# A change to a kernel

A Trainium2 kernel in raw Bass for eight cores. Each change is traced through the code before it is run; then its result is given, and at the end why.

## The inputs

From the reference program:

~~~python
D_MODEL = 1024
BATCH = 8
SEQ = 2048
DEPTH = 2
DEC_BATCH = 128
DEC_SEQ = 8
PAST_LEN = 16384
PAGE_SIZE = 128
N_EVEN = (DEPTH + 1) // 2
N_ODD = DEPTH // 2
D_POOL = D_MODEL // 2
POOL_WINDOWS = (2, 4, 8, 16)
N_POOL_GROUPS = len(POOL_WINDOWS)
POOL_GROUP = D_POOL // N_POOL_GROUPS
POOL_BUF = max(POOL_WINDOWS) - 1
D_SCONV = D_MODEL // 2
CONV_W = 3
CONV_BUF = CONV_W - 1
D_PROJ0 = D_POOL + 3 * D_SCONV
D_MIX0 = D_POOL + D_SCONV
D_GATE = D_MODEL
CHUNK = 128
N_SG_HEADS = 8
SG_HEAD = D_GATE // N_SG_HEADS
D_FF = 2816
N_MOD = 6
EPS = 1e-6
kernel_name = "hybrid_pool_sconv_sgmlp_convffn_step"
def setup_inputs(seed: int = 0) -> dict:
    key = jax.random.key(seed)
    ks = jax.random.split(key, 32)
    n = lambda k, s, sc=1.0: jax.random.normal(k, s, jnp.float32) * sc
    return {
        "x_prompt": n(ks[0], (BATCH, SEQ, D_MODEL)),
        "x_sample": n(ks[1], (DEC_BATCH, DEC_SEQ, D_MODEL)),
        "state_pool": n(ks[2], (N_EVEN, DEC_BATCH, POOL_BUF, D_POOL)),
        "state_sconv": n(ks[3], (N_EVEN, DEC_BATCH, CONV_BUF, D_SCONV)),
        "state_ffn": n(ks[4], (DEPTH, DEC_BATCH, CONV_BUF, 2 * D_FF)),
        "c_prompt": n(ks[5], (BATCH, D_MODEL)),
        "c_sample": n(ks[6], (DEC_BATCH, D_MODEL)),
        "norm_mix": 1.0 + n(ks[7], (DEPTH, D_MODEL), 0.02),
        "norm_ffn": 1.0 + n(ks[8], (DEPTH, D_MODEL), 0.02),
        "w_ada": n(ks[9], (DEPTH, D_MODEL, N_MOD * D_MODEL), 0.3 * D_MODEL ** -0.5),
        "b_ada": n(ks[10], (DEPTH, N_MOD * D_MODEL), 0.02),
        "w_in0": n(ks[11], (N_EVEN, D_MODEL, D_PROJ0), D_MODEL ** -0.5),
        "w_pool": n(ks[12], (N_EVEN, N_POOL_GROUPS, POOL_GROUP, POOL_GROUP), POOL_GROUP ** -0.5),
        "s_pool": 1.0 + n(ks[13], (N_EVEN, D_POOL), 0.05),
        "sconv_w": n(ks[14], (N_EVEN, CONV_W, D_SCONV), CONV_W ** -0.5),
        "sconv_b": n(ks[15], (N_EVEN, D_SCONV), 0.02),
        "w_out0": n(ks[16], (N_EVEN, D_MIX0, D_MODEL), D_MIX0 ** -0.5),
        "w_uv1": n(ks[17], (N_ODD, D_MODEL, 2 * D_GATE), D_MODEL ** -0.5),
        "g_v1": 1.0 + n(ks[18], (N_ODD, D_GATE), 0.02),
        "w_s1": n(ks[19], (N_ODD, N_SG_HEADS, CHUNK, CHUNK), CHUNK ** -0.5),
        "b_s1": 1.0 + n(ks[20], (N_ODD, N_SG_HEADS, CHUNK), 0.02),
        "w_out1": n(ks[21], (N_ODD, D_GATE, D_MODEL), D_GATE ** -0.5),
        "ffn_up": n(ks[22], (DEPTH, D_MODEL, 2 * D_FF), D_MODEL ** -0.5),
        "ffn_conv_w": n(ks[23], (DEPTH, CONV_W, 2 * D_FF), CONV_W ** -0.5),
        "ffn_conv_b": n(ks[24], (DEPTH, 2 * D_FF), 0.02),
        "ffn_down": n(ks[25], (DEPTH, D_FF, D_MODEL), D_FF ** -0.5),
        "norm_final": 1.0 + n(ks[26], (D_MODEL,), 0.02),
    }
~~~

## The kernel

This version passes the check below. Parts that the changes do not touch are left out, as marked.

~~~python
import numpy as np
from contextlib import ExitStack
import concourse.bass as bass
import concourse.mybir as mybir
from concourse.bass_utils import run_bass_kernel_spmd
F32 = mybir.dt.float32
BF16 = mybir.dt.bfloat16
AF = mybir.ActivationFunctionType
ALU = mybir.AluOpType
NCORES = 8
D = 1024
SEQ = 2048
# ... lines 13 to 19 stand in the diff
EW = 1188
P_NM, P_NF, P_NFIN, P_BADA, P_SPOOL, P_SCW, P_SCB, P_FCW, P_FCB = 0, 16, 32, 40, 136, 140, 152, 156, 420
NPAR = 508
class _Op:
    __slots__ = ("eng", "fn", "deps", "lidx", "sig", "val", "dma", "lane", "gen", "need", "phase", "nmm")
class Sched:
    ENGS = ("pe", "act", "dve", "pool", "sp")
    CE = ("pe", "act", "dve", "pool")
    def __init__(self, nlanes):
        self.ops = []
        self.eng_ops = {e: [] for e in self.ENGS}
# ... lines 31 to 37 left out
    def _expand(keys):
        out = []
        for k in keys:
            if isinstance(k, tuple) and k[0] == "scr" and len(k) == 2:
                out += [("scr", k[1], 0), ("scr", k[1], 1), ("scr", k[1], 2)]
            else:
                out.append(k)
        return out
    def add(self, eng, fn, reads=(), writes=(), dma=False):
        reads = self._expand(reads)
        writes = self._expand(writes)
        op = _Op()
        op.phase, op.nmm = self.phase, 1
        op.eng, op.fn, op.dma, op.sig, op.val = eng, fn, dma, False, None
        op.lidx = len(self.eng_ops[eng])
        deps = {}
        for k in reads:
            w = self.lw.get(k)
            if w is not None:
                deps[w] = True
        for k in writes:
            w = self.lw.get(k)
            if w is not None and w not in deps:
                deps[w] = False
            for r in self.rd.get(k, ()):
                if r not in deps:
                    deps[r] = False
        if dma:
            nl = self.nlanes[eng]
            i = self.dma_count[eng]
            self.dma_count[eng] += 1
            op.lane, op.gen = i % nl, i // nl
            prev = self.lane_last.get((eng, op.lane))
            if prev is not None:
                deps[prev] = True
            self.lane_last[(eng, op.lane)] = op
        op.deps = deps
        for k in reads:
            self.rd.setdefault(k, []).append(op)
        for k in writes:
            self.lw[k] = op
            self.rd[k] = []
        self.ops.append(op)
        self.eng_ops[eng].append(op)
        return op
    def resolve(self):
        waited = {e: {} for e in self.ENGS}
        for op in self.ops:
# ... lines 86 to 100 left out
            for key, y in best.items():
                if y.dma:
                    if waited[F].get(key, -1) >= y.gen:
                        continue
                    waited[F][key] = y.gen
                else:
                    if waited[F].get(key, -1) >= y.lidx:
# ... lines 108 to 118 left out
    def emit(self, block, handles, sems, lane_sems):
        names = {"pe": "tensor", "act": "scalar", "dve": "vector", "pool": "gpsimd", "sp": "sync"}
        for eng in self.ENGS:
            ops = self.eng_ops[eng]
            def body(e, ops=ops, eng=eng):
                for op in ops:
                    for y in op.need:
                        if y.dma:
                            e.wait_ge(lane_sems[(y.eng, y.lane)], 16 * (y.gen + 1))
                        else:
                            e.wait_ge(sems[y.eng], y.val)
                    ins = op.fn(e)
                    if op.dma:
                        ins.then_inc(lane_sems[(eng, op.lane)], 16)
                    elif op.sig:
                        ins.then_inc(sems[eng], 1)
# ... lines 135 to 137 left out
def build_program():
    nc = bass.Bass("TRN2", target_bir_lowering=False)
    def din(name, shape):
        return nc.dram_tensor(name, list(shape), F32, kind="ExternalInput").ap()
    def dout(name, shape):
        return nc.dram_tensor(name, list(shape), F32, kind="ExternalOutput").ap()
    xp_d = din("xp", [128, 8, SEQ])
    xs_d = din("xs", [128, 8, 128])
    ct_d = din("ct", [128, 8, 17])
# ... lines 147 to 162 left out
    yp_d = dout("yp", [128, 8, SEQ])
    ys_d = dout("ys", [128, 8, 128])
# ... lines 165 to 168 left out
    ofp_d = dout("o_ffn_p", [2, 128, NCH_FF, 2])
    ofs_d = dout("o_ffn_s", [2, 128, NCH_FF, 160])
    osg_d = dout("o_sgv", [128, D])
    es = ExitStack()
    def sb(name, shape, dt=F32):
        return es.enter_context(nc.sbuf_tensor(name, list(shape), dt))
    xa_t = sb("xa", [128, 8, 1152])
    xb_t = sb("xb", [128, 8, 1024])
    ha_t = sb("ha", [128, 8, 1152], BF16)
    hb_t = sb("hb", [128, 8, 1024], BF16)
    R_t = sb("R", [128, NR * RW], BF16)
# ... lines 180 to 189 stand in the diff
    id_t = sb("ident", [128, 128])
    nh_t = sb("nh", [128, 9])
    rs_t = sb("rs", [128, 9])
    rc_t = sb("rc", [128, 16])
    cpool_t = sb("cpool", [128, 4, 15])
    csc_t = sb("csc", [128, 4, 2])
    cffn_t = sb("cffn", [128, NCH_FF, 2])
    opp_t = sb("opp", [128, 4, 15])
    osp_t = sb("osp", [128, 4, 2])
    ffp_t = sb("ffp", [128, NCH_FF, 2])
    ssv_t = sb("ssv", [128, 9])
    rv_t = sb("rv", [128, 9])
    fix_t = sb("fix", [128, 16])
    PP = [es.enter_context(nc.psum_tensor(f"pp{i}", [128, 1024], F32)) for i in range(3)]
    pS = es.enter_context(nc.psum_tensor("pS", [128, 512], F32))
    pN = es.enter_context(nc.psum_tensor("pN", [128, 512], F32))
# ... lines 206 to 208 left out
    def add(eng, fn, reads=(), writes=(), dma=False):
        if mode["emit"]:
            return S.add(eng, fn, reads=reads, writes=writes, dma=dma)
        return None
    pctr = [0]
    def newpair():
        i = pctr[0] % 3
        pctr[0] += 1
        return i
    def PK(i, h=None):
        return [("pp", i, 0), ("pp", i, 1)] if h is None else [("pp", i, h)]
    SK, NK = ("pS",), ("pN",)
# ... lines 221 to 228 stand in the diff
    def EK(i, *parts):
        return [("E", i, p) for p in (parts or (0, 1, 2))]
    def YK(i, *parts):
        return [("Y", i, p) for p in (parts or (0, 1))]
    def esamp(i):
        return E[i][:, 1026:1186].rearrange("p (b w) -> p b w", w=10)
    def Ybf(i):
        return Y[i][:, :].bitcast(BF16)
    def par(c0, n=1):
        return par_t[:, c0:c0 + n]
    def v3(ap):
        return ap.rearrange("p (b s) -> p b s", s=8)
    def modp(c):
        return mod_t[:, c, 0:1]
    A_, B_ = Stream(), Stream()
    for st, i, x, h, w in ((A_, 0, xa_t, ha_t, 1152), (B_, 1, xb_t, hb_t, 1024)):
        st.i, st.x, st.h, st.w, st.samp = i, x, h, w, i == 0
        st.cw = 1184 if st.samp else 1024
    def xK(st, k, *tis):
        return [("x", st.i, k, t) for t in (tis or ((0, 1, 2) if st.samp else (0, 1)))]
    def hK(st, k, *tis):
        return [("h", st.i, k, t) for t in (tis or ((0, 1, 2) if st.samp else (0, 1)))]
    class WStream:
        def __init__(self):
            self.specs = []
            self.reset()
        def reset(self):
            self.i = 0
            self.issued = 0
# ... lines 258 to 263 stand in the diff
            if mode["pass"] == 1:
                self.specs.append(spec)
                return 0
            i = self.i
            self.i += 1
            assert self.specs[i] == spec, (self.specs[i], spec)
            if self.issued <= i:
                self.tick()
            assert self.issued > i, ("weight slots exhausted", spec)
            return self.slot_of[i]
        def free(self, s):
            if mode["emit"]:
                self.later.append(s)
        def tick(self):
            if not mode["emit"]:
                return
            for s in self.later:
# ... lines 281 to 287 stand in the diff
                self._issue(self.specs[self.issued], s)
                self.issued += 1
        def _issue(self, spec, s):
            kind = spec[0]
            n = 2048
            if kind == "ada":
                src = wada_d[spec[1], spec[2]]
            elif kind == "up":
                src = fup_d[spec[1], spec[2]]
            elif kind == "down":
                _, l, q, mp = spec
                n = (THIRD[q + 1] - THIRD[q]) * 256
                src = fdn_d[l, mp][:, THIRD[q] * 256: THIRD[q + 1] * 256]
# ... lines 301 to 303 left out
            else:
                src = {"in0": win0_d, "out0": wout0_d, "uv1": wuv1_d, "out1": wout1_d}[kind][spec[1]]
            add("pool", lambda e, s=s, src=src, n=n: e.dma_start(out=wsl[s][:, 0:n], in_=src),
                writes=[("w", s)], dma=True)
    W = WStream()
    def wap(s, k, mm):
        return wsl[s][:, k * 256 + mm * 128: k * 256 + mm * 128 + 128]
    def gemm(out_ap, okeys, terms, reads, treads=None, start=True, stop=True):
        n = len(terms)
        for i, (l, r) in enumerate(terms):
            rk = list(reads) + (list(treads[i]) if treads is not None else [])
            add("pe", lambda e, l=l, r=r, i=i: e.matmul(out_ap, lhsT=l, rhs=r, start=(start and i == 0),
                                                       stop=(stop and i == n - 1)), reads=rk, writes=okeys)
    def hterms(st, slot, mm, c0, n):
        return [(wap(slot, k, mm), st.h[:, k, c0:c0 + n]) for k in range(8)]
    def h_main(st, slot, mm, pr, tis=(0, 1)):
        for ti in tis:
            gemm(PP[pr][:, ti * 512:(ti + 1) * 512], PK(pr, ti), hterms(st, slot, mm, ti * 512, 512),
                 [("w", slot)], [hK(st, k, ti) for k in range(8)])
    def h_samp(st, slot, mm, c0=0):
        gemm(pS[:, c0:c0 + 128], [SK], hterms(st, slot, mm, 1024, 128), [("w", slot)],
             [hK(st, k, 2) for k in range(8)])
    def act(out, in_, func, reads, writes, **kw):
        add("act", lambda e: e.activation(out=out, in_=in_, func=func, **kw), reads=reads, writes=writes)
    def stt(out, in0, scalar, in1, op0, op1, reads, writes):
        add("dve", lambda e: e.scalar_tensor_tensor(out=out, in0=in0, scalar=scalar, in1=in1, op0=op0, op1=op1),
            reads=reads, writes=writes)
    def tt(out, in0, in1, op, reads, writes, eng="dve"):
        add(eng, lambda e: e.tensor_tensor(out=out, in0=in0, in1=in1, op=op), reads=reads, writes=writes)
    def pcopy(out, in_, reads, writes):
        add("pool", lambda e: e.tensor_copy(out=out, in_=in_), reads=reads, writes=writes)
    def pset(ap, v, writes):
        add("pool", lambda e: e.memset(ap, v), writes=writes)
    def load(out, in_, writes, reads=()):
        add("sp", lambda e: e.dma_start(out=out, in_=in_), reads=reads, writes=writes, dma=True)
    octr = [0]
    def store(out, in_, reads):
        octr[0] += 1
        add("sp", lambda e: e.dma_start(out=out, in_=in_), reads=reads, writes=[("out", octr[0])], dma=True)
    BG = {"early": [], "gens": [], "armed": True, "calls": {}, "subs": {}, "stage": None, "c": 0, "done": 0}
    def bg_stage(name, early, gens, armed):
        assert not BG["gens"] and not BG["early"]
        BG.update(stage=name, early=list(early), gens=list(gens), armed=False, c=0, done=0)
        if armed:
            bg_arm()
    def bg_sub():
        while BG["early"] or (BG["armed"] and BG["gens"]):
            q = BG["early"] or BG["gens"]
            try:
                next(q[0])
                if BG["armed"]:
                    BG["done"] += 1
                return True
            except StopIteration:
                q.pop(0)
        return False
    def pump():
        W.tick()
        if not BG["armed"]:
            bg_sub()
            return
        BG["c"] += 1
# ... lines 366 to 372 stand in the diff
    def bg_arm():
        BG["armed"] = True
    def bg_end():
        assert BG["armed"]
        while bg_sub():
            pass
        BG["calls"][BG["stage"]], BG["subs"][BG["stage"]] = BG["c"], BG["done"]
    def run(gen):
        for _ in gen:
            pass
    bgs_v = bg_t[:, 0:2, :].rearrange("p a b -> p (a b)").rearrange("p (k n) -> p k n", n=128)
    bgk01 = [("bg", 0), ("bg", 1)]
    def sq_main(st, ti, ks):
        off = ti * 512
        for k in ks:
            act(st.h[:, k, off:off + 512], st.x[:, k, off:off + 512], AF.Square, xK(st, k, ti), hK(st, k, ti),
                scale=1.0 / 32)
    def sq_samp(st):
        act(st.h[:, :, 1024:1152], st.x[:, :, 1024:1152], AF.Square, [("x", 0, k, 2) for k in range(8)],
            [("h", 0, k, 2) for k in range(8)], scale=1.0 / 32)
    def sums(st, ti):
        for tb in range(4 if ti < 2 else 1):
            c = ti * 512 + tb * 128
            gemm(pN[:, c // 128:c // 128 + 1], [NK],
                 [(st.h[:, k, c:c + 128], ones_bf[:, 0:1]) for k in range(8)], ["ones"],
                 [hK(st, k, ti) for k in range(8)])
    def rstd_pow(c0, n):
        add("dve", lambda e: e.tensor_scalar(out=rs_t[:, c0:c0 + n], in0=pN[:, c0:c0 + n], scalar1=1.0, scalar2=EPS,
                                             op0=ALU.mult, op1=ALU.add), reads=[NK], writes=[("rs", c0 // 4)])
        tt(rs_t[:, c0:c0 + n], rs_t[:, c0:c0 + n], nh_t[:, 0:n], ALU.pow, [("rs", c0 // 4), "nh"], [("rs", c0 // 4)],
           eng="pool")
    def bcast(ti):
        for tb in range(4 if ti < 2 else 1):
# ... lines 406 to 411 stand in the diff
        if ti < 2:
# ... lines 413 to 420 stand in the diff
                            hK(st, k, ti), bias=modp(sh + k))
# ... lines 422 to 429 stand in the diff
               bgk01 + [("mod", sc + k) for k in range(8)], bgk01)
            yield
# ... lines 432 to 437 stand in the diff
                yield
        if st.samp:
# ... lines 440 to 467 stand in the diff
        if not fst.get("open"):
# ... lines 469 to 499 stand in the diff
            for mm in range(2):
                c = (2 * i + mm) * 17
                gemm(pN[:, c:c + 17], [NK], [(wap(slot, k, mm), sc_t[:, k, :]) for k in range(8)],
                     [("w", slot), "sc"])
            W.free(slot)
        yield
        yield
        c = 2 * s
        ks = [("mod", c + a) for a in range(4)]
        tt(mod_t[:, c:c + 4, :], pN[:, 0:68].rearrange("p (j n) -> p j n", n=17),
           par(P_BADA + l * 48 + c, 4).unsqueeze(2).to_broadcast([128, 4, 17]), ALU.add, [NK, "par"], ks)
        for base, pb in ((8, P_NM), (32, P_NF)):
            if base <= c < base + 8:
                stt(mod_t[:, c:c + 4, :], mod_t[:, c:c + 4, :], 1.0,
                    par(pb + l * 8 + c - base, 4).unsqueeze(2).to_broadcast([128, 4, 17]), ALU.add, ALU.mult,
                    ks + ["par"], ks)
        yield
        yield
    def ada_gens(l, a, b):
        return [g_ada(l, s) for s in range(a, b, 2)]
    def residual(st, m, pr, gate):
        stt(st.x[:, m, 0:1024], PP[pr][:, :], modp(gate + m), st.x[:, m, 0:1024], ALU.mult, ALU.add,
            PK(pr) + xK(st, m, 0, 1) + [("mod", gate + m)], xK(st, m, 0, 1))
    def residual_samp(st, mp, gate):
        m = 2 * mp
        tt(tms_t[:, :, :, :], pS[:, 0:256].rearrange("p (m b s) -> p m b s", m=2, s=8),
           mod_t[:, gate + m:gate + m + 2, 1:17].unsqueeze(3).to_broadcast([128, 2, 16, 8]), ALU.mult,
           [SK, ("mod", gate + m), ("mod", gate + m + 1)], ["tms"])
        xv = st.x[:, m:m + 2, 1024:1152].rearrange("p m (b s) -> p m b s", s=8)
        ks = xK(st, m, 2) + xK(st, m + 1, 2)
        tt(xv, xv, tms_t[:, :, :, :], ALU.add, ["tms"] + ks, ks)
    class Unit:
        def __init__(self, st, spec, mp, rhs, rkeys, srhs, skeys, gate):
# ... lines 533 to 554 stand in the diff
        def dve(self):
# ... lines 556 to 569 stand in the diff
            spec = (kind, mp) if kind != "down" else ("down", l, q, mp)
            out.append(Unit(st, spec, mp, rhs, rk, sr, sk, gate))
        return out
    def flush():
        while Q:
            Q.pop(0).emit()
            pump()
        bg_arm()
    RSP = 8 * RW
    def rsp_f32(off_bytes, n):
        b = RSP * 2 + off_bytes
        return R_t[:, b // 2: b // 2 + 2 * n].bitcast(F32), RK(b, n * 4)
    def mixer0(st):
# ... lines 583 to 586 left out
        slots = {}
        wp = {}
        def P_pre(g):
            ei = g % 3
            if st.i == 0:
                pset(E[ei][:, 0:15], 0.0, EK(ei, 0, 1))
                a, k = exts[g % 2]
                load(ap3(a, 23), stp_d[:, g, :, :], k)
            else:
                pcopy(E[ei][:, 0:15], cpool_t[:, g, :], [("cpool", g)], EK(ei, 0, 1))
        def P_S1(g):
# ... lines 598 to 601 left out
            pr = newpair()
# ... lines 603 to 648 left out
        def P_S2b(g):
# ... lines 650 to 653 left out
            pr = newpair()
# ... lines 655 to 671 left out
        def C_S1(i):
            ei = (i + 1) % 2
            mm = i % 2
# ... lines 675 to 753 left out
    def mixer1_consts2():
# ... lines 755 to 759 left out
        for ap, k in ((wm_ap, WMK), (wb_ap, WBK)):
            add("pool", lambda e, ap=ap: e.affine_select(out=ap, in_=ap, pattern=[[0, 8], [1, 128]],
                                                         compare_op=ALU.is_ge, fill=0.0, base=0, channel_multiplier=-1),
                reads=k, writes=k)
# ... lines 764 to 767 left out
    def mixer1(st):
# ... lines 769 to 772 left out
        def V_S1(jb):
# ... lines 774 to 776 left out
            pr = newpair()
# ... lines 778 to 785 left out
        def V_S2(jb):
            add("dve", lambda e: e.tensor_scalar(out=rv_t[:, jb:jb + 1], in0=ssv_t[:, jb:jb + 1], scalar1=1.0 / D,
                                                 scalar2=EPS, op0=ALU.mult, op1=ALU.add),
                reads=[("ssv", jb)], writes=[("rv", jb)])
# ... lines 790 to 826 left out
        def Z_main(hd):
            pr = newpair()
# ... lines 829 to 839 left out
        def Z_samp(hd):
# ... lines 841 to 844 left out
            tt(vn4[:, hd, 1024:1152], pS[:, 0:128], Y[yi][:, 1024:1152], ALU.mult, [SK] + YK(yi, 1), vnk(hd, 8))
        su = None
        for hd in range(9):
            if hd < 8:
                yi = hd % 3
                if hd % 2 == 0:
                    su = W.get(("uv1", hd // 2))
                pr = newpair()
                h_main(st, su, hd % 2, pr, (0,))
            if hd == 0:
                V_S3(nblk - 1)
            if hd > 0 and st.samp:
                Z_samp(hd - 1)
            if hd < 8:
                h_main(st, su, hd % 2, pr, (1,))
                act(Y[yi][:, 0:1024], PP[pr][:, :], AF.Gelu_apprx_tanh, PK(pr), YK(yi, 0))
            pump()
            if hd > 0:
                Z_main(hd - 1)
            if hd < 8:
                if st.samp:
                    h_samp(st, su, hd % 2)
                    act(Y[yi][:, 1024:1152], pS[:, 0:128], AF.Gelu_apprx_tanh, [SK], YK(yi, 1))
                if hd % 2 == 1:
                    W.free(su)
            pump()
        rhs = [vn4[:, k, 0:1024] for k in range(8)]
        rk = [RK(k * 2304, 2048) for k in range(8)]
        sr = [vn4[:, k, 1024:1152] for k in range(8)]
        sk = [vnk(k, 8) for k in range(8)]
# ... lines 875 to 881 stand in the diff
            return j if c == 0 else 22 + j
        def pre(j, c):
            if j >= 22:
                return
            ei, cc = ub(j, c), cc_of(j, c)
            if st.i == 0:
                pset(E[ei][:, 0:2], 0.0, EK(ei, 0))
                load(E[ei][:, 1026:1186], stf_d[l][:, cc, :], EK(ei, 2))
            else:
                pcopy(E[ei][:, 0:2], cffn_t[:, cc, :], [("cffn", cc)], EK(ei, 0))
        def up(j, c, slot):
# ... lines 893 to 895 left out
            pr = newpair()
            if st.samp:
                h_samp(st, slot, c)
                act(esamp(ei)[:, :, 2:10], v3(pS[:, 0:128]), AF.Copy, [SK], EK(ei, 2))
                store(ofs_d[l][:, cc, :], E[ei][:, 1026:1186], EK(ei, 2))
            h_main(st, slot, c, pr)
            act(E[ei][:, 2:1026], PP[pr][:, :], AF.Copy, PK(pr), EK(ei, 1))
            act(Y[ei][:, 0:n], E[ei][:, 2:2 + n], AF.Identity, EK(ei) + ["par"], YK(ei), scale=par(wb + 2), bias=par(bb))
            t, tk = (cffn_t, "cffn") if st.i == 0 else (ffp_t, "ffp")
            pcopy(t[:, cc, :], E[ei][:, 1024:1026], EK(ei, 1), [(tk, cc)])
        def tap(j, c, tp):
            ei, cc = ub(j, c), cc_of(j, c)
            wb = P_FCW + (l * NCH_FF + cc) * 3
            stt(Y[ei][:, 0:n], E[ei][:, tp:tp + n], par(wb + tp), Y[ei][:, 0:n], ALU.mult, ALU.add,
                EK(ei) + YK(ei) + ["par"], YK(ei))
        def gelu(j):
            yi = ub(j, 0)
            act(Y[yi][:, 0:n], Y[yi][:, 0:n], AF.Gelu_apprx_tanh, YK(yi), YK(yi))
        def mult(j):
            yg, yv = ub(j, 0), ub(j, 1)
            s = slot_n(j)
            tt(Rslot(s, 0, n), Y[yg][:, 0:n], Y[yv][:, 0:n], ALU.mult, YK(yg) + YK(yv), slotK(s, 0, n))
        def third_units(q):
            return slot_units(st, "down", [slot_n(j) for j in range(THIRD[q], THIRD[q + 1])], 40, l, q)
        ncarry = len(Q)
# ... lines 921 to 926 stand in the diff
                tap(j - 1, 0, 0)
            pre(j, 0)
# ... lines 929 to 1001 stand in the diff
        load(xa_t[:, :, 1024:1152], xs_d[:, :, :], [("x", 0, k, 2) for k in range(8)])
        for g in range(2):
            a, k = rsp_f32((4864, 0)[g], 368)
            load(a.rearrange("p (b w) -> p b w", w=23), stp_d[:, g, :, :], k)
            pset(E[g][:, 0:15], 0.0, EK(g, 0, 1))
        for k in range(8):
            load(xa_t[:, k, 512:1024], xp_d[:, k, 512:1024], xK(A_, k, 1))
        pset(ones_bf[:, :], 1.0, ["ones"])
        pset(nh_t[:, :], -0.5, ["nh"])
        pset(id_t[:, :], 1.0, ["ident"])
        add("pool", lambda e: e.affine_select(out=id_t[:, :], in_=id_t[:, :], pattern=[[1, 128]], compare_op=ALU.is_ge,
                                              fill=0.0, base=0, channel_multiplier=-1), reads=["ident"], writes=["ident"])
        add("pool", lambda e: e.affine_select(out=id_t[:, :], in_=id_t[:, :], pattern=[[-1, 128]], compare_op=ALU.is_ge,
                                              fill=0.0, base=0, channel_multiplier=1), reads=["ident"], writes=["ident"])
        for t in range(15):
            pset(rc_t[:, t:t + 1], 1.0 / (t + 1), [("rc", t)])
    def program():
# ... lines 1019 to 1024 stand in the diff
        ada = ada_gens(0, 0, 8)
        for g in ada[:3]:
            run(g)
            W.tick()
# ... lines 1029 to 1057 stand in the diff
        ffn(B_, 0, 7)
        bg_end()
        bg_stage("m1A", [], norm_gens(B_, 0) + ada_gens(1, 20, 24), False)
        mixer1(A_)
        bg_end()
        bg_stage("m1B", [], norm_gens(A_, 1), False)
        mixer1(B_)
        bg_end()
        bg_stage("f1A", [], norm_gens(B_, 1), False)
        ffn(A_, 1, 8)
        bg_end()
        bg_stage("f1B", [], [g_final(A_)], False)
        ffn(B_, 1, 7, last=True)
    for p in range(3):
# ... lines 1072 to 1074 left out
        Q.clear()
        W.later = []
    out_keys = [k for k in S.lw if isinstance(k, tuple) and k[0] == "out"]
    S.add("sp", lambda e: None, reads=out_keys)
# ... lines 1079 to 1094 left out
def kernel(x_prompt, x_sample, state_pool, state_sconv, state_ffn, c_prompt, c_sample,
# ... lines 1096 to 1104 left out
    par = np.zeros((128, NPAR), f32)
# ... lines 1106 to 1135 left out
    for i in range(NCORES):
        sl = slice(16 * i, 16 * i + 16)
        xp = x_prompt[i].T.reshape(8, 128, SEQ).transpose(1, 0, 2)
        xs = x_sample[sl].reshape(128, D).T.reshape(8, 128, 128).transpose(1, 0, 2)
        c17 = np.concatenate([c_prompt[i:i + 1], c_sample[sl]], axis=0)
        ct = c17.T.reshape(8, 128, 17).transpose(1, 0, 2)
# ... lines 1142 to 1180 left out
~~~

## The check

Each version is built for the chip and then run in the instruction-level simulator with its race detector on. The run must end, and the outputs must be finite and agree with the reference within bounds. A version can fail by a data race, a semaphore race, a deadlock, NaN or inf, wrong values, a read of memory that it has not written, or a refusal by the build. The simulator fills memory that was never written with NaN and refuses most reads of bytes that still belong to an earlier tile.

## Change 1, to the kernel above

~~~diff
--- before.py
+++ after.py
@@ -13,7 +13,7 @@
 DFF = 2816
 NCH_FF = 44
 EPS = 1e-6
-NS_W = 8
+NS_W = 7
 THIRD = (0, 8, 15, 22)
 NR = 12
 RW = 1216
@@ -180,10 +180,10 @@
     E = [sb(f"E{i}", [128, EW]) for i in range(3)]
     Y = [sb(f"Y{i}", [128, EW]) for i in range(3)]
     bg_t = sb("bg", [128, 4, 512])
+    rstd_t = sb("rstd", [128, 1152])
     wsl = [sb(f"wsl{i}", [128, 2048], BF16) for i in range(NS_W)]
     tms_t = sb("tms", [128, 2, 16, 8])
     par_t = sb("par_t", [128, NPAR])
-    ct_t = sb("ct_t", [128, 8, 17])
     sc_t = sb("sc_t", [128, 8, 17], BF16)
     mod_t = sb("mod", [128, 48, 17])
     ones_bf = sb("ones_bf", [128, 128], BF16)
@@ -221,8 +221,14 @@
     def RK(b0, nb):
         return [("R", g) for g in range(b0 // 128, (b0 + nb + 127) // 128)]
     def slotK(s, c0=0, n=1184):
+        if s >= NR:
+            return [("hx", s)]
         return RK(s * RW * 2 + c0 * 2, n * 2)
+    ha_flat = ha_t[:, :, :].rearrange("p k n -> p (k n)")
     def Rslot(s, c0, n):
+        if s >= NR:
+            b0 = 6144 + (s - NR) * RW
+            return ha_flat[:, b0 + c0: b0 + c0 + n]
         return R_t[:, s * RW + c0: s * RW + c0 + n]
     def Rsamp(s):
         return R_t[:, s * RW + 1026: s * RW + 1186].rearrange("p (b w) -> p b w", w=10)[:, :, 0:8]
@@ -258,6 +264,7 @@
             self.busy = [None] * NS_W
             self.slot_of = {}
             self.later = []
+            self.limit = 10 ** 6
         def get(self, spec):
             if mode["pass"] == 0:
                 return 0
@@ -281,7 +288,7 @@
                 assert self.busy[s] is not None
                 self.busy[s] = None
             self.later = []
-            while self.issued < len(self.specs) and None in self.busy:
+            while self.issued < min(len(self.specs), self.limit) and None in self.busy:
                 s = self.busy.index(None)
                 self.busy[s] = self.issued
                 self.slot_of[self.issued] = s
@@ -366,7 +373,7 @@
         if mode["pass"] == 0:
             return
         n, c = BG["subs"][BG["stage"]], BG["calls"][BG["stage"]]
-        target = -(-n * BG["c"] // max(1, c - 1))
+        target = -(-n * BG["c"] * 10 // max(1, 9 * c))
         while BG["done"] < target:
             if not bg_sub():
                 break
@@ -406,6 +413,11 @@
             c = ti * 4 + tb
             gemm(pN[:, tb * 128:(tb + 1) * 128], [NK], [(rs_t[:, c:c + 1].to_broadcast([128, 128]), id_t[:, :])],
                  [("rs", 0), ("rs", 1), ("rs", 2), "ident"])
+    def rcopy(ti):
+        n = 512 if ti < 2 else 128
+        act(rstd_t[:, ti * 512:ti * 512 + n], pN[:, 0:n], AF.Copy, [NK], [("rstd", ti)])
+    def rst(ti):
+        return rstd_t[:, ti * 512:ti * 512 + (512 if ti < 2 else 128)]
     def g_apply(st, ti, which):
         sh, sc = (0, 8) if which == 0 else (24, 32)
         off = ti * 512
@@ -413,8 +425,8 @@
             for k0 in range(0, 10, 2):
                 if k0 < 8:
                     for k in (k0, k0 + 1):
-                        stt(bg_t[:, k % 4, :], st.x[:, k, off:off + 512], modp(sc + k), pN[:, 0:512], ALU.mult, ALU.mult,
-                            xK(st, k, ti) + [NK, ("mod", sc + k)], [("bg", k % 4)])
+                        stt(bg_t[:, k % 4, :], st.x[:, k, off:off + 512], modp(sc + k), rst(ti), ALU.mult, ALU.mult,
+                            xK(st, k, ti) + [("rstd", ti), ("mod", sc + k)], [("bg", k % 4)])
                 if k0 >= 2:
                     for k in (k0 - 2, k0 - 1):
                         act(st.h[:, k, off:off + 512], bg_t[:, k % 4, :], AF.Identity, [("bg", k % 4), ("mod", sh + k)],
@@ -422,8 +434,8 @@
                 if k0 < 8:
                     yield
         else:
-            tt(bgs_v, st.x[:, :, 1024:1152], pN[:, 0:128].unsqueeze(1).to_broadcast([128, 8, 128]), ALU.mult,
-               [("x", 0, k, 2) for k in range(8)] + [NK], bgk01)
+            tt(bgs_v, st.x[:, :, 1024:1152], rst(2).unsqueeze(1).to_broadcast([128, 8, 128]), ALU.mult,
+               [("x", 0, k, 2) for k in range(8)] + [("rstd", 2)], bgk01)
             b4 = bgs_v.rearrange("p k (b s) -> p k b s", s=8)
             h4 = st.h[:, :, 1024:1152].rearrange("p k (b s) -> p k b s", s=8)
             tt(b4, b4, mod_t[:, sc:sc + 8, 1:17].unsqueeze(3).to_broadcast([128, 8, 16, 8]), ALU.mult,
@@ -432,6 +444,7 @@
             tt(h4, b4, mod_t[:, sh:sh + 8, 1:17].unsqueeze(3).to_broadcast([128, 8, 16, 8]), ALU.add,
                bgk01 + [("mod", sh + k) for k in range(8)], [("h", 0, k, 2) for k in range(8)])
     def g_stats(st):
+        nt = 3 if st.samp else 2
         for ti in range(2):
             for k0 in (0, 4):
                 sq_main(st, ti, range(k0, k0 + 4))
@@ -440,28 +453,44 @@
             sq_samp(st)
             yield
         yield
-        for ti in range(3 if st.samp else 2):
+        for ti in range(nt):
             sums(st, ti)
         yield
         yield
         rstd_pow(0, 9 if st.samp else 8)
         yield
         yield
+        yield
+        for ti in range(nt):
+            bcast(ti)
+            yield
+            yield
+            rcopy(ti)
+            yield
     def g_norm(st, which):
         yield from g_stats(st)
         for ti in range(3 if st.samp else 2):
-            bcast(ti)
-            yield
-            yield
             yield from g_apply(st, ti, which)
             yield
     def norm_gens(st, which):
         return [g_norm(st, which)]
+    def g_mix(*gens):
+        gens = list(gens)
+        while gens:
+            for g in list(gens):
+                try:
+                    next(g)
+                    yield
+                except StopIteration:
+                    gens.remove(g)
+    def g_seq(gens):
+        for g in gens:
+            yield from g
     fst = {"n": 0}
     stg_a = ha_t[:, :, :].rearrange("p k n -> p (k n)").bitcast(F32)
     def stage_slot(n=1):
         i = fst["n"]
-        if i + n > 9:
+        if i + n > 6:
             i = 0
         fst["n"] = i + n
         ks = [("fs", i + a) for a in range(n)]
@@ -469,31 +498,25 @@
             fst["open"] = True
             ks += [("h", 0, k, t) for k in range(8) for t in range(3)]
         return stg_a[:, i * 512:(i + n) * 512], ks
-    def g_fin_apply(st, ti):
-        off = ti * 512
-        if ti < 2:
+    def fin_one(st, k, c0, n, rs_ap, rkeys):
+        o, ks = stage_slot()
+        stt(o[:, 0:n], st.x[:, k, c0:c0 + n], par(P_NFIN + k), rs_ap, ALU.mult, ALU.mult,
+            xK(st, k, c0 // 512) + rkeys + ["par"], ks)
+        store(yp_d[:, k, st.i * 1024 + c0: st.i * 1024 + c0 + n], o[:, 0:n], ks[:1])
+    def g_final(st):
+        yield from g_stats(st)
+        for ti in range(2):
             for k in range(8):
-                o, ks = stage_slot()
-                stt(o, st.x[:, k, off:off + 512], par(P_NFIN + k), pN[:, 0:512], ALU.mult, ALU.mult,
-                    xK(st, k, ti) + [NK, "par"], ks)
-                store(yp_d[:, k, st.i * 1024 + off: st.i * 1024 + off + 512], o, ks[:1])
+                fin_one(st, k, ti * 512, 512, rst(ti), [("rstd", ti)])
                 if k % 2:
                     yield
-        else:
-            o, ks = stage_slot(2)
-            o3 = o.rearrange("p (k n) -> p k n", n=128)
-            tt(bgs_v, st.x[:, :, 1024:1152], pN[:, 0:128].unsqueeze(1).to_broadcast([128, 8, 128]), ALU.mult,
-               [("x", 0, k, 2) for k in range(8)] + [NK], bgk01)
-            tt(o3, bgs_v, par(P_NFIN, 8).unsqueeze(2).to_broadcast([128, 8, 128]), ALU.mult, bgk01 + ["par"], ks)
-            store(ys_d[:, :, :], o3, ks[:2])
-            yield
-    def g_final(st):
-        yield from g_stats(st)
-        for ti in range(3 if st.samp else 2):
-            bcast(ti)
-            yield
-            yield
-            yield from g_fin_apply(st, ti)
+        o, ks = stage_slot(2)
+        o3 = o.rearrange("p (k n) -> p k n", n=128)
+        tt(bgs_v, st.x[:, :, 1024:1152], rst(2).unsqueeze(1).to_broadcast([128, 8, 128]), ALU.mult,
+           [("x", 0, k, 2) for k in range(8)] + [("rstd", 2)], bgk01)
+        tt(o3, bgs_v, par(P_NFIN, 8).unsqueeze(2).to_broadcast([128, 8, 128]), ALU.mult, bgk01 + ["par"], ks)
+        store(ys_d[:, :, :], o3, ks[:2])
+        yield
     def g_ada(l, s):
         slots = [W.get(("ada", l, s)), W.get(("ada", l, s + 1))]
         for i, slot in enumerate(slots):
@@ -533,22 +556,25 @@
             self.st, self.spec, self.mp, self.gate = st, spec, mp, gate
             self.rhs, self.rkeys, self.srhs, self.skeys = rhs, rkeys, srhs, skeys
             self.prs = []
-        def pe(self):
+        def pe_a(self):
             st, nk = self.st, len(self.rhs)
-            slot = W.get(self.spec)
+            self.slot = slot = W.get(self.spec)
             self.prs = []
             if st.samp:
                 for mm in range(2):
                     gemm(pS[:, mm * 128:(mm + 1) * 128], [SK],
                          [(wap(slot, k, mm), self.srhs[k]) for k in range(nk)], [("w", slot)], self.skeys)
-            for mm in range(2):
-                pr = newpair()
-                self.prs.append(pr)
-                for ti in range(2):
-                    gemm(PP[pr][:, ti * 512:(ti + 1) * 512], PK(pr, ti),
-                         [(wap(slot, k, mm), self.rhs[k][:, ti * 512:(ti + 1) * 512]) for k in range(nk)],
-                         [("w", slot)], self.rkeys)
-            W.free(slot)
+            self.pe_m(0)
+        def pe_b(self):
+            self.pe_m(1)
+            W.free(self.slot)
+        def pe_m(self, mm):
+            pr = newpair()
+            self.prs.append(pr)
+            for ti in range(2):
+                gemm(PP[pr][:, ti * 512:(ti + 1) * 512], PK(pr, ti),
+                     [(wap(self.slot, k, mm), self.rhs[k][:, ti * 512:(ti + 1) * 512]) for k in range(len(self.rhs))],
+                     [("w", self.slot)], self.rkeys)
         def dve_samp(self):
             if self.st.samp:
                 residual_samp(self.st, self.mp, self.gate)
@@ -556,14 +582,16 @@
             for mm in range(2):
                 residual(self.st, 2 * self.mp + mm, self.prs[mm], self.gate)
         def emit(self):
-            self.pe()
+            self.pe_a()
             self.dve_samp()
+            pump()
+            self.pe_b()
             self.dve()
     Q = []
     def slot_units(st, kind, slots, gate, l=None, q=None):
         rhs = [Rslot(s, 0, 1024) for s in slots]
         rk = [slotK(s, 0, 1024) for s in slots]
-        sr = [Rsamp(s) for s in slots]
+        sr = [Rsamp(s) for s in slots] if st.samp else []
         sk = [slotK(s, 1024, 160) for s in slots]
         out = []
         for mp in range(4):
@@ -875,7 +903,7 @@
         Q.extend(Unit(st, ("out1", mp), mp, rhs, rk, sr, sk, 16) for mp in range(4))
     def ffn(st, l, base, last=False):
         n = st.cw
-        slot_n = lambda j: (base + j) % NR
+        slot_n = lambda j: NR + j - 20 if last and j >= 20 else (base + j) % NR
         def ub(j, c):
             return (2 * j + (0 if c == 1 else 1)) % 3
         def cc_of(j, c):
@@ -921,6 +949,7 @@
         nemit = 0
         pre(0, 1)
         for j in range(22):
+            W.tick()
             slot = W.get(("up", l, j))
             if j >= 1:
                 tap(j - 1, 0, 1)
@@ -929,73 +958,119 @@
             up(j, 1, slot)
             if j >= 1:
                 gelu(j - 1)
-            pump()
-            tap(j, 1, 1)
             u = None
-            if j >= 1 and Q:
+            if j >= 1 and Q and not (last and j > 17):
                 u = Q.pop(0)
                 nemit += 1
-                u.pe()
+            if u is not None:
+                pump()
+            tap(j, 1, 1)
+            if u is not None:
+                u.pe_a()
                 u.dve_samp()
+                pump()
+                u.pe_b()
                 pump()
             if j >= 1:
                 mult(j - 1)
             tap(j, 1, 0)
             if u is not None:
                 u.dve()
-            if nemit == ncarry:
-                bg_arm()
-            pump()
             pre(j + 1, 1)
+            W.tick()
             up(j, 0, slot)
             W.free(slot)
+            if u is not None:
+                if nemit == ncarry:
+                    bg_arm()
+                pump()
             for q in range(2):
                 if j == THIRD[q + 1]:
                     Q.extend(third_units(q))
-        assert not Q, len(Q)
-        tap(21, 0, 1)
-        tap(21, 0, 0)
-        gelu(21)
-        mult(21)
         if st.i == 1:
             store(ofp_d[l], ffp_t[:, :, :], [("ffp", c) for c in range(NCH_FF)])
         if not last:
+            assert not Q, len(Q)
+            tap(21, 0, 1)
+            tap(21, 0, 0)
+            gelu(21)
+            mult(21)
             Q.extend(third_units(2))
-        else:
-            bg_end()
+            return
+        bg_end()
+        W.tick()
+        assert len(Q) == 2
+        for i in range(2):
+            u = Q.pop(0)
+            u.pe_a()
+            u.pe_b()
+            if i == 0:
+                tap(21, 0, 1)
+                tap(21, 0, 0)
+                gelu(21)
+                mult(21)
+            u.dve()
             W.tick()
-            slots = [W.get(("down", l, 2, mp)) for mp in range(4)]
-            js = [slot_n(j) for j in range(THIRD[2], 22)]
-            prs = {}
-            for ti in range(2):
-                for m in range(8):
-                    if m % 2 == 0:
-                        pr = newpair()
-                    hh = m % 2
-                    gemm(PP[pr][:, hh * 512:(hh + 1) * 512], PK(pr, hh),
-                         [(wap(slots[m // 2], k, m % 2), Rslot(s, ti * 512, 512)) for k, s in enumerate(js)],
-                         [("w", slots[m // 2])], [slotK(s, ti * 512, 512) for s in js])
-                    xs = st.x[:, m, ti * 512:(ti + 1) * 512]
-                    stt(xs, PP[pr][:, hh * 512:(hh + 1) * 512], modp(40 + m), xs, ALU.mult, ALU.add,
-                        PK(pr, hh) + xK(st, m, ti) + [("mod", 40 + m)], xK(st, m, ti))
-                    sq_main(st, ti, [m])
-                    if ti == 1 and m == 1:
-                        sums(st, 0)
-                        rstd_pow(0, 4)
-                    if ti == 1 and m == 3:
-                        bcast(0)
-                    if ti == 1 and m >= 4:
-                        next(gf, None)
-                if ti == 0:
-                    gf = g_fin_apply(st, 0)
-            run(gf)
-            sums(st, 1)
-            rstd_pow(4, 4)
-            bcast(1)
-            run(g_fin_apply(st, 1))
+        slots = [W.get(("down", l, 2, mp)) for mp in range(4)]
+        js = [slot_n(j) for j in range(THIRD[2], 22)]
+        segs = ((0, 512), (512, 256), (768, 256))
+        fq = []
+        half = [0]
+        def halfbank():
+            if half[0] % 2 == 0:
+                half.append(newpair())
+            half[0] += 1
+            return half[-1], (half[0] - 1) % 2
+        def seg_sums(si):
+            c0, n = segs[si]
+            for c in range(c0, c0 + n, 128):
+                gemm(pN[:, c // 128:c // 128 + 1], [NK], [(st.h[:, k, c:c + 128], ones_bf[:, 0:1]) for k in range(8)],
+                     ["ones"], [("hs", k, si) for k in range(8)])
+            add("dve", lambda e, a=c0 // 128, z=(c0 + n) // 128: e.tensor_scalar(
+                out=rs_t[:, a:z], in0=pN[:, a:z], scalar1=1.0, scalar2=EPS, op0=ALU.mult, op1=ALU.add),
+                reads=[NK], writes=[("rst", si)])
+            tt(rs_t[:, c0 // 128:(c0 + n) // 128], rs_t[:, c0 // 128:(c0 + n) // 128], nh_t[:, 0:n // 128], ALU.pow,
+               [("rst", si), "nh"], [("rst", si)], eng="pool")
+        def seg_bcast(si):
+            c0, n = segs[si]
+            pr, hh = halfbank()
+            for c in range(0, n, 128):
+                t = (c0 + c) // 128
+                gemm(PP[pr][:, hh * 512 + c:hh * 512 + c + 128], PK(pr, hh),
+                     [(rs_t[:, t:t + 1].to_broadcast([128, 128]), id_t[:, :])], [("rst", si), "ident"])
+            for k in range(8):
+                fq.append((k, c0, n, PP[pr][:, hh * 512:hh * 512 + n], PK(pr, hh)))
+        def fin_pop(n):
+            for _ in range(n):
+                if fq:
+                    fin_one(st, *fq.pop(0))
+        for si, (c0, n) in enumerate(segs):
+            for m in range(8):
+                pr, hh = halfbank()
+                gemm(PP[pr][:, hh * 512:hh * 512 + n], PK(pr, hh),
+                     [(wap(slots[m // 2], k, m % 2), Rslot(s, c0, n)) for k, s in enumerate(js)],
+                     [("w", slots[m // 2])], [slotK(s, c0, n) for s in js])
+                xs = st.x[:, m, c0:c0 + n]
+                ti = c0 // 512
+                stt(xs, PP[pr][:, hh * 512:hh * 512 + n], modp(40 + m), xs, ALU.mult, ALU.add,
+                    PK(pr, hh) + xK(st, m, ti) + [("mod", 40 + m)], xK(st, m, ti))
+                act(st.h[:, m, c0:c0 + n], xs, AF.Square, xK(st, m, ti),
+                    [("hs", m, si)] + hK(st, m, ti), scale=1.0 / 32)
+                if si > 0 and m == 2:
+                    seg_sums(si - 1)
+                if si > 0 and m == 6:
+                    seg_bcast(si - 1)
+                if m >= 6 or si == 2:
+                    fin_pop(1)
+        fin_pop(8)
+        seg_sums(2)
+        fin_pop(8)
+        seg_bcast(2)
+        fin_pop(99)
     def setup():
-        load(ct_t[:, :, :], ct_d[:, :, :], ["ct"])
-        act(sc_t[:, :, :], ct_t[:, :, :], AF.Silu, ["ct"], ["sc"])
+        ct_ap = Y[0][:, 0:136].rearrange("p (k n) -> p k n", n=17)
+        load(ct_ap, ct_d[:, :, :], YK(0))
+        act(sc_t[:, :, :], ct_ap, AF.Silu, YK(0), ["sc"])
         load(par_t[:, :], par_d[:, :], ["par"])
         for k in range(8):
             load(xa_t[:, k, 0:512], xp_d[:, k, 0:512], xK(A_, k, 0))
@@ -1019,6 +1094,7 @@
         pctr[0] = 0
         fst.clear()
         fst["n"] = 0
+        W.limit = 9
         W.tick()
         setup()
         sq_main(A_, 0, range(8))
@@ -1029,29 +1105,33 @@
         sums(A_, 0)
         rstd_pow(0, 4)
         run(ada[3])
-        W.tick()
         bcast(0)
+        rcopy(0)
         run(g_apply(A_, 0, 0))
         sq_main(A_, 1, range(8))
         sq_samp(A_)
         sums(A_, 1)
         sums(A_, 2)
         rstd_pow(4, 5)
+        W.limit = 10 ** 6
+        W.tick()
         bcast(1)
+        rcopy(1)
+        bcast(2)
+        rcopy(2)
         run(g_apply(A_, 1, 0))
-        bcast(2)
         run(g_apply(A_, 2, 0))
         for k in range(8):
             load(xb_t[:, k, 0:512], xp_d[:, k, 1024:1536], xK(B_, k, 0), reads=[("mod", 15)])
         for k in range(8):
             load(xb_t[:, k, 512:1024], xp_d[:, k, 1536:2048], xK(B_, k, 1), reads=[("mod", 15)])
-        bg_stage("m0A", [], ada_gens(0, 8, 12) + norm_gens(B_, 0) + ada_gens(0, 12, 20), True)
+        bg_stage("m0A", [], ada_gens(0, 8, 14) + [g_mix(g_norm(B_, 0))] + ada_gens(0, 14, 20), True)
         mixer0(A_)
         bg_end()
-        bg_stage("m0B", [], ada_gens(0, 20, 24) + norm_gens(A_, 1), False)
+        bg_stage("m0B", [], norm_gens(A_, 1), False)
         mixer0(B_)
         bg_end()
-        bg_stage("f0A", ada_gens(1, 0, 8), norm_gens(B_, 1) + ada_gens(1, 8, 12), False)
+        bg_stage("f0A", ada_gens(0, 20, 24) + ada_gens(1, 0, 8), norm_gens(B_, 1) + ada_gens(1, 8, 12), False)
         ffn(A_, 0, 8)
         bg_end()
         bg_stage("f0B", ada_gens(1, 12, 20), norm_gens(A_, 0), False)
~~~

### Trace

1. Hunks in the diff's order.
 - `NS_W` goes from 8 to 7, which is one `wsl` slot of 4096 B per partition fewer.
 - `rstd_t` [128,1152] F32 is added (4608 B) and `ct_t` (544 B) removed.
 - `slotK` and `Rslot` send slots s >= 12 into `ha_t` from bf16 element 6144, under key `("hx", s)`.
 - `W.limit` caps prefetch, and `pump` paces to 90 % of its calls.
 - `rcopy` and `rst` are new: `pN` is copied to `rstd_t`, and `g_apply` reads `rstd_t`.
 - `g_stats` now does the broadcasts. `g_mix` and `g_seq` are new. `stage_slot` wraps at 6 instead of 9.
 - `fin_one` and a new `g_final` replace `g_fin_apply`.
 - `Unit.pe` is split into `pe_a` and `pe_b`, with a pump between.
 - `ffn` changes `slot_n`, pump places and the `last` tail, which now works in segments (0,512), (512,256), (768,256) with `halfbank`, `seg_sums`, `seg_bcast`, `fin_pop`.
 - `setup` stages ct in `Y[0]`, and `program` reorders the ada stages.

2. Space. 4608 - 4096 - 544 = -32 B, so SBUF does not grow.

3. Weight slots. `W.limit = 9` holds while the first four ada generators take specs 0 to 7. `get` needs at most `issued > 7`, which 9 allows, and the limit is lifted before `mixer0`. In `ffn` the held slots are one "up", one unit and two ada, so 4 of 7. In the tail, four "down" slots are held after both remaining units were freed. The assertion is not reached.

4. Staged ct. `load(ct_ap, ..., YK(0))` writes 136 floats of `Y[0]`, and the Silu reads them under `YK(0)`. Later `Y[0]` writers carry the same keys. Closed.

5. `rstd_t` producers. In the prologue `rcopy(0)` follows `bcast(0)` and precedes `g_apply(A_, 0, 0)`; `rcopy(1)` and `rcopy(2)` likewise precede their readers. In `g_stats` each `bcast(ti)` is followed after two yields by `rcopy(ti)`, and background generators run one after another, since `g_mix` is given a single generator. `rcopy` reads one PSUM operand on ScalarE and writes SBUF, which is legal.

6. Modulation columns. ada s = 20..23 (columns 40..47) is now early in f0A. Each `g_ada` shows four yields, so two need 8 subs. Before arming, the units at j = 1..4 give 15 pumps. The first "down" residual with gate 40 is at j = 9. Columns 24..39 (s = 12..19) are written in m0A, before `norm_gens(A_, 1)`. Layer 1's s = 8..11 overwrite gate columns 16..23 only after the four carried units. Closed.

7. Units in the last `ffn`. The carry is 4, popped at j = 1..4. The first third is queued at j = 8 and popped at 9..12. The second is queued at 15, and with `not (last and j > 17)` only j = 16 and 17 pop. Two are left, as `assert len(Q) == 2` wants.

8. Could `("hx", 12)` race with the squares that `g_final(A_)` puts in `ha_t`? Slots 12 and 13 cover elements 6144 to 8576 of 9216, and six stage slots end at 3072 floats = 6144 elements, so they are disjoint. For the squares, armed pumps number 1 + 16 + 8 = 25. The target reaches n at call 23, within j = 17, so all of `g_final` is emitted before `mult(20)` at j = 21. `rstd_pow` on VectorE waits for the PE `sums` that read those squares, and `mult(20)` comes later in the same strict-FIFO engine queue (the Trainium skill's TensorE page gives ACT/DVE as strict FIFO). The writes are ordered after the last reads.

9. `rs_t` under `("rst", si)`. The old PE readers in `bcast` are followed by `rcopy`, whose output `fin_one` on VectorE waits for before the tail's `tensor_scalar`. Ordered through that chain. The `("hs", k, si)` squares are written together with `hK`, so earlier "up" reads of `hb_t` are ordered and `seg_sums` sees its writers.

10. The tail's PSUM rotation. `halfbank` gives two halves of each `newpair()`, and `newpair` is `pctr[0] % 3`, so six halves in a cycle: call n and call n + 6 are one bank. No other `newpair` runs in the loop.
 - si = 0: m = 0..7 are calls 0..7. `fin_pop(1)` at m = 6, 7 finds `fq` empty.
 - si = 1: m = 0..6 are calls 8..14. At m = 6 `seg_bcast(0)` takes call 15 and puts 8 entries in `fq`, each holding `PP[pr][:, hh * 512:hh * 512 + n]` with n = 512.

11. Does every entry get popped before call 21? By `if m >= 6 or si == 2: fin_pop(1)`:
 - si = 1, m = 6 pops k = 0.
 - m = 7 (call 16) pops k = 1.
 - si = 2, m = 0 (call 17) pops k = 2; m = 1 (18) k = 3; m = 2 (19) k = 4; m = 3 (20) k = 5.
 - si = 2, m = 4 takes call 21, and its gemm is emitted before that trip's pop. 21 mod 6 = 3 = 15 mod 6, with both calls odd, so hh = 1 in the same pair.

 The gemm writes columns 0..255 of that bank with the down-projection of segment 2, m = 4. Then `fin_pop(1)` emits `fin_one` for k = 6 with `rs_ap` on that bank, and m = 5 pops k = 7 from it too.

12. Do the keys save it? `add` looks only at ops already emitted. The gemm waits for the reads of k = 0..5, and `fin_one` for k = 6 takes as its RAW dependency the newest writer of `PK(pr, hh)`, that gemm. Everything is ordered, so there is no race; the data is simply the wrong matrix. By the Trainium skill's PSUM page `first_mm` clears bits but not data, so columns 256..511 still hold the rstd broadcast, while 0..255 hold raw projection sums.

13. Effect. `yp` for k = 6 and 7, sequence columns 1024..1279, becomes x * norm_final * (a signed projection sum) instead of x * norm_final * rstd. That is 2 x 128 x 256 elements per core, finite, with error of the order of the values themselves.

14. The other segments. `seg_bcast(1)` takes call 24, followed by call 25 (m = 7), and its eight entries are gone after two pops and `fin_pop(8)`. `seg_bcast(2)` takes call 26 and nothing follows. Both are sound. `seg_bcast` matmuls are single 128-column groups in one bank, so a later start flag harms no open sum.

15. Weighing. Space, weight slots, the `ha_t` overlay and the ada order close. The one fault is the early reuse of segment 0's rstd half-bank: six pops come before a reuse that needs eight. It happens on every schedule, since emission order fixes it, and gives finite, ordered, wrong outputs. The forecast is wrong values in `yp`.

Verdict before the run: it gives wrong values (chance of passing: 4 in 100).

### Result

The version failed with a data race.

~~~text
RaceCondition: Single-core race (core 0)
READ(hb) without proper synchronization with prior op WRITE(hb) which is Activation instruction #944, but this READ is only synchronized with Activation instructions through #943.
Prior Instruction I-12339 : ACT Activation out=[dt.bfloat16@hb_set:[[8192, 128], [1, 512]]] in=[dt.float32@xb_set:[[8192, 128], [1, 512]], 0, 0.03125, 0] func=ActivationFunctionType.Square 
Current Instruction I-9955 :  PE Matmult out=[dt.float32@pN_set:[[512, 128], [1, 1]]] in=[dt.bfloat16@ones_bf_set:[[128, 128], [1, 1]], dt.bfloat16@hb_set:[[8192, 128], [1, 128]]] start_tensor_calc=True stop_tensor_calc=False tile_size=(128, 128) tile_position=(0, 0) 
~~~

## Trying a fix

PE `Matmult` I-9955 reads `hb` while unordered after ACT `Square` I-12339, Activation #944; its wait reaches only #943. Width 512 and `pN` output fit segment 0 in `seg_sums`. `gemm` takes `list(treads[i])`, and `hK` gives a list of keys per term. The change passes bare tuples, so `list(("hs", k, si))` becomes the three keys "hs", k and si, which nothing writes. The Square's key ("hs", m, si) is never looked up. Each term needs a list holding that tuple, which covers all three segments. Steps 10 to 13 also hold: segment 0's broadcast takes call 15, call 21 reuses that half-bank, and only six of eight `fin_one` reads precede it. Popping two per trip emits all eight by call 18; renaming banks would need more lines.

~~~diff
--- before.py
+++ after.py
@@ -1026,5 +1026,5 @@
             for c in range(c0, c0 + n, 128):
                 gemm(pN[:, c // 128:c // 128 + 1], [NK], [(st.h[:, k, c:c + 128], ones_bf[:, 0:1]) for k in range(8)],
-                     ["ones"], [("hs", k, si) for k in range(8)])
+                     ["ones"], [[("hs", k, si)] for k in range(8)])
             add("dve", lambda e, a=c0 // 128, z=(c0 + n) // 128: e.tensor_scalar(
                 out=rs_t[:, a:z], in0=pN[:, a:z], scalar1=1.0, scalar2=EPS, op0=ALU.mult, op1=ALU.add),
@@ -1062,5 +1062,5 @@
                     seg_bcast(si - 1)
                 if m >= 6 or si == 2:
-                    fin_pop(1)
+                    fin_pop(2)
         fin_pop(8)
         seg_sums(2)
~~~

Each sum term now waits for its own Square, emitted earlier, so no cycle of waits arises. Segment 0's eight outputs are popped at calls 15, 16, 17 and 18, before call 21. Segment 1 pops two at m = 6, two at m = 7, and the rest in `fin_pop(8)`. Stage slots still wrap at six under their keys, and no space is added. The remaining risk is a further race in the overlay or `rs_t` that the first message hid. Chance of passing: 86 in 100.

The patched version passed the check.

The run confirms that the two hunks together pass; the patched version was not run on a chip. The first hunk cures the race by adding exactly the edge from each term's Square to its matmul. The second was not tested alone, and no run showed the wrong outputs it guards against, so it rests on the recount alone. No part of the change is given up.

## Why change 1 failed

The deciding rule is in the code: `gemm` iterates over each `treads[i]`, so each must be a list, or another collection, of keys, and a bare key is split into its parts. Before the change `sums` passed `hK(...)`, which returns such a list, and that protected the older reads.

A chip could be harmed too. The Trainium skill's overview calls unsynchronised concurrent access a real hazard, and `seg_sums(2)` follows the last Squares with no ordering on them. Stale `hb` would spoil the sums (not run).

The trace in hindsight. Step 9 went wrong. It said of the `("hs", k, si)` squares that "`seg_sums` sees its writers", assuming that equal-looking tuples on both sides match. The printed `rk = list(reads) + (list(treads[i]) if treads is not None else [])`, set against `hK` returning a list of tuples, would have shown that the tuple is taken apart. Step 12's "there is no race" holds only for the PSUM bank, not for the version.

The fault of steps 10 to 13 recounts correctly, but no run shows its wrong result, because the race was reported first. The patched version does not have it, since all eight pops come before the reuse. The ranking in step 15 missed the race altogether.

Step 8 has a small slip: `g_final(A_)` has 29 yields, counting one after each `sq_main`. With 25 armed pumps the rounded-up target then reaches 29 at call 22, not 23. That call is also within j = 17, so its conclusion stands.

To carry over. When new code passes dependency keys to a helper that wraps each item in `list(...)`, expand one item by hand and check that the resulting keys are the ones a writer registered.
